# A change to a kernel

A Trainium2 kernel in Tile. Each change is traced through the code before it is run; then its result is given, and at the end why.

## The inputs

From the reference program:

~~~python
D_MODEL = 1024
BATCH = 1
SEQ = 512
DEPTH = 1
CHUNK = 64
N_META = 16
Q_BLOCK = 128
N_PAD = Q_BLOCK - N_META
PREFIX = N_PAD + N_META
MIX_WIDTH = D_MODEL
RET_HEADS = 4
RET_DV = (MIX_WIDTH // 2) // RET_HEADS
RET_DK = RET_DV // 2
FOX_HEADS = 8
FOX_DH = (MIX_WIDTH // 2) // FOX_HEADS
D_FF = 2816
CONV_W = 3
ROPE_BASE = 10000.0
EPS = 1e-6
NEG = -1e30
RET_QK = RET_HEADS * RET_DK
RET_V = RET_HEADS * RET_DV
FOX_W = FOX_HEADS * FOX_DH
SPLIT_POINTS = (RET_QK, 2 * RET_QK, 2 * RET_QK + RET_V, 2 * RET_QK + 2 * RET_V,
                2 * RET_QK + 2 * RET_V + FOX_W, 2 * RET_QK + 2 * RET_V + 2 * FOX_W,
                2 * RET_QK + 2 * RET_V + 3 * FOX_W)
IN_WIDTH = 2 * RET_QK + 2 * RET_V + 3 * FOX_W + FOX_HEADS
GRID_W = 64
CTX_LEN = 256
N_HEADS = 16
Q_RANK = 256
KV_RANK = 128
NOPE_DIM = 64
ROPE_DIM = 32
V_DIM = 64
ROPE_THETA = 10000.0
ATTN_SCALE = (NOPE_DIM + ROPE_DIM) ** -0.5
CONV_CH = D_MODEL
CONV_WIDTH = 31
CONV_HALF = CONV_WIDTH // 2
def setup_inputs(seed=0):
    out = dict(first_inputs(seed))
    for name, value in second_inputs(seed + 1).items():
        if name != "x":
            out[name + "_2"] = value
    return out
def setup_inputs(seed=0):
    import zlib
    import numpy as np
    out = dict(_drawn_inputs(seed))
    spreads = {}
    factors = {'ret_norm_g': 3.005,
     'conv_b': 2.776,
     'ctx_2': 3.897,
     'norm1_g_2': 6.185,
     'q_norm_g_2': 8.0,
     'kv_norm_g_2': 8.0,
     'conv_b_2': 42.561,
     'conv_ln_g_2': 27.794,
     'conv_ln_b_2': 51.421,
     'final_g_2': 8.187,
     'norm2_g_2': 4.949}
    for name, (base, spread) in spreads.items():
        noise = np.random.default_rng([zlib.crc32(name.encode()), seed]).standard_normal(out[name].shape)
        drawn = base * np.exp(spread * noise) if base else spread * noise
        out[name] = __import__('jax').numpy.asarray(drawn.astype(out[name].dtype))
    for name, factor in factors.items():
        out[name] = (out[name] * factor).astype(out[name].dtype)
    return out
~~~

## The kernel

This version passes the check below. Parts that the changes do not touch are left out, as marked.

~~~python
from contextlib import ExitStack
import numpy as np
import concourse.bass as bass
import concourse.tile as tile
from concourse import mybir
F32 = mybir.dt.float32
F32R = mybir.dt.float32r
BF16 = mybir.dt.bfloat16
F16 = mybir.dt.float16
I32 = mybir.dt.int32
U32 = mybir.dt.uint32
AF = mybir.ActivationFunctionType
ALU = mybir.AluOpType
AX = mybir.AxisListType
P = 128
D = 1024
KT = 8
SEQ = 512
NM = 16
NT = SEQ + NM
H1 = NT // 2
C0 = 12
NF = NT - C0
H2 = NF // 2
NCV = 15
EPS = 1e-6
NFF = 22
def f(ap):
    return ap.bitcast(F32)
class Kern:
    def __init__(self, ctx, tc, a, out):
        self.ctx, self.tc, self.nc, self.a, self.out = ctx, tc, tc.nc, a, out
        self.n = 0
        self.bg = []
        self.ssacc = {}
        self.pre = []
    def t(self, pool, shape, dt, tag, bufs=1):
        self.n += 1
        return pool.tile(shape, dt, tag=tag, name=f"{tag}_{self.n}", bufs=bufs)
    def setup(self):
        nc = self.nc
        ctx, tc = self.ctx, self.tc
        self.cp = ctx.enter_context(tc.tile_pool(name="cp", bufs=1))
        self.wp = ctx.enter_context(tc.tile_pool(name="wp", bufs=1))
        self.gp = ctx.enter_context(tc.tile_pool(name="gp", bufs=1))
        self.ident = self.const("ident", "c_ident")
        self.ones = self.t(self.cp, [P, P], F32, "ones")
        nc.vector.memset(self.ones, 1.0)
        self.zero = self.t(self.cp, [P, 8], F32, "zero")
        nc.vector.memset(self.zero, 0.0)
    def psum(self, stack, name, **tags):
        self.pp = stack.enter_context(self.tc.tile_pool(name=name, bufs=1, space=bass.MemoryType.PSUM))
        self.ptags = tags
    def pt(self, tag):
        banks, bufs = self.ptags[tag]
        return self.t(self.pp, [P, 512] if banks == 1 else [P, banks, 512], F32, "ps" + tag, bufs=bufs)
    def const(self, tag, name):
        src = self.a[name]
        t = self.t(self.cp, list(src.shape), src.dtype, tag)
        self.nc.sync.dma_start(t, src)
        return t
    def sub(self, eng, dst, x, hi):
        if eng == "pool":
            self.nc.gpsimd.tensor_tensor(dst, x, f(hi), op=ALU.subtract)
        else:
            self.nc.vector.tensor_tensor(dst, x, f(hi), op=ALU.subtract)
    def split(self, src, hi, lo, hi_eng="act", lo_eng="dve"):
        nc = self.nc
        if hi_eng == "act":
            nc.scalar.activation(hi, src, AF.Copy)
        else:
            nc.vector.tensor_copy(hi, src)
        self.sub(lo_eng, lo, src, hi)
    def prefetch(self, src, lo_eng="dve"):
        self.pre.append((src.tensor.name, src.offset, self.load_w(src, lo_eng, pre=True)))
    def load_w(self, src, lo_eng="dve", pre=False):
        if self.pre and not pre:
            name, off, w = self.pre.pop(0)
            assert (name, off) == (src.tensor.name, src.offset)
            return w
        n = 1
        for s in src.shape[1:]:
            n *= s
        assert n <= 1024
        raw = self.t(self.wp, [P, 1024], F32, "wraw", bufs=3)
        hi = self.t(self.wp, [P, 1024], F32R, "whi", bufs=2)
        lo = self.t(self.wp, [P, 1024], F32R, "wlo", bufs=2)
        shp = list(src.shape[1:])
        def v(t):
            t = t[:, :n]
            if len(shp) == 2:
                t = t.rearrange("p (a b) -> p a b", b=shp[1])
            return t
        self.nc.sync.dma_start(v(raw), src)
        self.split(raw[:, :n], hi[:, :n], lo[:, :n], lo_eng=lo_eng)
        return v(hi), v(lo)
    def mm3(self, outs, wh, wl, xh, xl, first, last):
        nc = self.nc
        for o, c in outs:
            nc.tensor.matmul(o, wh, xh[:, c], start=first, stop=False)
        for o, c in outs:
            nc.tensor.matmul(o, wh, xl[:, c], start=False, stop=False)
        for o, c in outs:
            nc.tensor.matmul(o, wl, xh[:, c], start=False, stop=last)
    def lin(self, outs, w, xh, xl, ks=None, first=True, last=True):
        wh, wl = w
        ks = ks if ks is not None else [(k, k) for k in range(wh.shape[1])]
        for i, (kw, kx) in enumerate(ks):
            self.mm3(outs, wh[:, kw], wl[:, kw], xh[:, kx], xl[:, kx],
                     first and i == 0, last and i == len(ks) - 1)
    def warm(self, fn):
        t = self.t(self.cp, [P, 1], F32, "warm")
        self.nc.scalar.activation(t, self.ones[:, :1], fn)
    def offs(self, n):
        m = 1 if n <= 512 else 2
        h = n // m
        o = [0] if h <= P else sorted(set(list(range(0, h - P + 1, P)) + [h - P]))
        return [(b, h * b, x, min(h, P)) for b in range(m) for x in o]
    def newton(self, pool, v, dst):
        nc = self.nc
        nc.scalar.activation(dst, v, AF.Sqrt)
        nc.vector.reciprocal(dst, dst)
        u = self.t(pool, [P, 8], F32, "nwu", bufs=2)[:v.shape[0], :v.shape[1]]
        nc.vector.tensor_tensor(u, v, dst, op=ALU.mult)
        nc.vector.scalar_tensor_tensor(u, u, -0.5, dst, op0=ALU.mult, op1=ALU.mult)
        nc.vector.scalar_tensor_tensor(dst, u, 1.5, dst, op0=ALU.add, op1=ALU.mult)
    def bank(self, pt, b):
        return pt[:, b] if len(pt.shape) == 3 else pt
    def ss_mm(self, ss, sq, first, last):
        o = self.offs(sq.shape[-1])
        rows, nb = o[0][3], len(o)
        c = self.bank(ss, 0)[:rows]
        if first:
            self.nc.tensor.matmul(c[:, :nb], self.ones[:, :rows], self.zero[:, :nb], start=True, stop=False)
        for i, (_, h, x, m) in enumerate(o):
            self.nc.tensor.matmul(c[:, i:i + 1], sq[:, h + x:h + x + m], self.ones[:, 0:1], start=False, stop=False)
        if last:
            self.nc.tensor.matmul(c[:, :nb], self.ones[:, :rows], self.zero[:, :nb], start=False, stop=True)
    def rstd_cols(self, ss, n, scale, pool):
        o = self.offs(n)
        v = self.t(pool, [P, 8], F32, "nwv", bufs=2)[:o[0][3], :len(o)]
        y = self.t(pool, [P, 8], F32, "nwy", bufs=2)[:o[0][3], :len(o)]
        self.nc.vector.tensor_scalar(v, self.bank(ss, 0)[:o[0][3], :len(o)], scale, EPS, op0=ALU.mult, op1=ALU.add)
        self.newton(pool, v, y)
        return y
    def row(self, dst, ps, y, n):
        nc = self.nc
        for i, (b, h, x, m) in enumerate(self.offs(n)):
            nc.tensor.matmul(self.bank(ps, b)[:, x:x + m], y[:, i:i + 1].to_broadcast([m, P]), self.ident[:m, :m],
                             start=True, stop=True)
        if n <= 512:
            nc.scalar.activation(dst, self.bank(ps, 0)[:, :n], AF.Copy)
        else:
            nc.scalar.activation(dst.rearrange("p (a b) -> p a b", a=2), ps[:, :, :n // 2], AF.Copy)
    def rstd(self, dst, ss, scale, pool):
        n = dst.shape[1]
        self.row(dst, ss, self.rstd_cols(ss, n, scale, pool), n)
    def ss_add(self, pool, ss, xk, k, n, gain=None, tag="sa", wd=NT):
        nc = self.nc
        w = xk.shape[-1]
        if k in (0, n - 1):
            sq = self.t(pool, [P, wd], F32, tag, bufs=2)[:, :w]
        else:
            sq = self.t(pool, [P, NT], F32, "nt", bufs=2)[:, :w]
        if gain is None:
            nc.scalar.activation(sq, xk, AF.Square)
        else:
            nc.scalar.activation(sq, xk, AF.Square, scale=gain)
        if k == 0:
            self.ssacc[tag] = sq
        elif k < n - 1:
            nc.vector.tensor_tensor(self.ssacc[tag], self.ssacc[tag], sq, op=ALU.add)
        if k == n - 2:
            self.ss_mm(ss, self.ssacc[tag], True, False)
        if k == n - 1:
            self.ss_mm(ss, sq, False, True)
    def norm_out(self, pool, x, rs, gain, hi, lo, bias=None, nk=KT):
        nc = self.nc
        n = x.shape[2]
        for k in range(nk):
            tmp = self.t(pool, [P, NT], F32, "nt", bufs=2)[:, :n]
            nc.vector.scalar_tensor_tensor(tmp, x[:, k], gain[:, k:k + 1], rs, op0=ALU.mult, op1=ALU.mult)
            if bias is None:
                self.split(tmp, hi[:, k], lo[:, k])
            else:
                nc.scalar.activation(hi[:, k], tmp, AF.Identity, bias=bias[:, k:k + 1])
                nc.vector.scalar_tensor_tensor(lo[:, k], tmp, bias[:, k:k + 1], f(hi[:, k]),
                                               op0=ALU.add, op1=ALU.subtract)
    def bg_run(self, n):
        for _ in range(n):
            if self.bg:
                self.bg.pop(0)()
# ... lines 193 to 201 left out
            def job(e, cb=cb, dst=dst):
                raw = self.t(self.wp, [P, 1024], F32, "wraw", bufs=3)
                nc.sync.dma_start(raw, a["w_mod"][e])
                scr = self.t(pool, [P, D], BF16, "scr")
                nc.vector.scalar_tensor_tensor(scr, raw, 1.0, cb, op0=ALU.mult, op1=ALU.mult,
                                               accum_out=dst[:, e:e + 1])
            for e in range(n):
                self.bg.append(lambda e=e, job=job: job(e))
    def block1(self):
# ... lines 211 to 220 left out
        ap = stack.enter_context(tc.tile_pool(name="attn", bufs=1))
        self.psum(stack, "psa", A=(2, 2), B=(1, 2), C=(2, 1))
        hT = self.t(self.gp, [P, KT, NT], F32, "X")
        ss = self.pt("A")
# ... lines 225 to 228 left out
        rs = self.t(ap, [P, NT], F32, "rs")
# ... lines 230 to 232 left out
        def h2(x):
            return x.rearrange("p (a b) -> p a b", a=2)
        def proj(src):
            w = self.load_w(src)
            pt = self.pt("C")
            self.lin([(pt[:, i, :H1], o2[i]) for i in range(2)], w, hh, hl)
            return pt[:, :, :H1]
# ... lines 240 to 279 left out
        ss = self.pt("C")
# ... lines 281 to 290 left out
        rs = self.t(self.cp, [P, NF], F32, "rsf")
# ... lines 292 to 296 left out
        fp = stack.enter_context(tc.tile_pool(name="ffn", bufs=1))
# ... lines 298 to 358 left out
    def ctx_load(self):
        t = self.t(self.gp, [P, KT, NT], F32, "X").rearrange("p a b -> p (a b)")
        h = self.t(self.gp, [P, KT * NT], F32R, "Z")
        def v(x, i):
            return x[:, KT * 256 * i:KT * 256 * (i + 1)].rearrange("p (a b) -> p a b", a=KT)
        cx = v(t, 0)
        self.nc.sync.dma_start(cx, self.a["ctxT"])
        return cx, v(h, 0), v(h, 1)
    def ctx_norm(self, pool, ctx):
        cx, ch, cl = ctx
        ss = self.pt("A")
        for k in range(KT):
            self.ss_add(pool, ss, cx[:, k], k, KT, tag="g")
        rs = self.t(pool, [P, 256], F32, "rc")
        self.rstd(rs, ss, 1.0 / D, pool)
        self.norm_out(pool, cx, rs, self.ac, ch, cl, bias=self.modc[:, 0:8])
    def ctx_proj(self, ctx):
        _, ch, cl = ctx
        self.ckr = self.t(self.cp, [P, 2, 256], F32, "ckr")
        for i, w in enumerate(("w2_ckv", "w2_kr")):
            pt = self.pt("A")
            self.lin([(pt[:, 0, :256], slice(0, 256))], self.load_w(self.a[w]), ch, cl)
            self.nc.scalar.activation(self.ckr[:, i], pt[:, 0, :256], AF.Copy)
# ... lines 382 to 425 left out
    def fox(self, ap, proj, h2, mh, ml, tt):
        nc, a = self.nc, self.a
        K = self
# ... lines 429 to 438 left out
            def __init__(s):
                s.qm = K.t(ap, [P, 8, 4], F32, "qm")
                s.km = K.t(ap, [P, 4, NM], F32, "km")
                nc.gpsimd.memset(s.qm, 0.0)
                s.q, s.k = {}, {}
# ... lines 444 to 463 left out
            def unit(s, p, hs, tp):
                h = 2 * p + hs
                r = slice(64 * hs, 64 * hs + 64)
                qh, ql = s.q[h]
                kh, kl = s.k[p]
                vh, vl = s.v
                nb = 2 * tp + 2
                pth = K.t(ap, [P, 4, 256], F32R, "u0", bufs=2)
                ptl = K.t(ap, [P, 4, 256], F32R, "u1", bufs=2)
                pmh = K.t(ap, [NM, 256], F32R, "pmh")
                pml = K.t(ap, [NM, 256], F32R, "pml")
                nc.gpsimd.memset(f(pth[:, nb - 1, :P]), 0.0)
                nc.gpsimd.memset(f(ptl[:, nb - 1, :P]), 0.0)
                for i2 in range(2):
                    i = 2 * tp + i2
                    c = NM + P * i
                    ns = c + P
                    sp = K.pt("A")
                    cols = [(0, 0, ns)] if ns <= 512 else [(0, 0, H1), (1, H1, H1)]
                    lg = [(sp[:, b, :w], slice(x, x + w)) for b, x, w in cols]
                    for o, x in lg:
                        nc.tensor.matmul(o, qh[:, c:c + P], kh[:, x], start=True, stop=False)
                    for o, x in lg:
                        nc.tensor.matmul(o, qh[:, c:c + P], kl[:, x], start=False, stop=False)
                    for o, x in lg:
                        nc.tensor.matmul(o, ql[:, c:c + P], kh[:, x], start=False, stop=False)
                    b, _, w = cols[-1]
                    nc.tensor.matmul(sp[:, b, w - P:w], identb, mask_b, start=False, stop=False)
                    for o, x in lg:
                        nc.tensor.matmul(o, selr[:, h:h + 1].to_broadcast([P, P]), K.cc[:, x], start=False, stop=True)
                    view = sp[:, :len(cols), :w]
                    mx = K.t(ap, [P, 1], F32, "mx", bufs=4)
                    nc.vector.tensor_reduce(mx, view, op=ALU.max, axis=AX.XY, negate=True)
                    pr = K.t(ap, [P, NT], F32, "pr", bufs=2)
                    sm = K.t(ap, [P, 1], F32, "smx", bufs=4)
                    nc.scalar.activation(pr[:, :ns].rearrange("p (a b) -> p a b", a=len(cols)), view, AF.Exp,
                                         bias=mx, accum_out=sm)
                    nc.vector.reciprocal(sm, sm)
                    nc.vector.tensor_scalar(pr[:, :ns], pr[:, :ns], sm, None, op0=ALU.mult)
                    tq = K.pt("B")
                    for j in range(i + 1):
                        cj = tt[j + 1][0]
                        nc.tensor.transpose(tq[:, j * P:j * P + P], pr[:, cj:cj + P], K.ident)
                    cs = slice(i2 * P, i2 * P + P)
                    K.split(tq[:, :(i + 1) * P].rearrange("p (a b) -> p a b", b=P), pth[:, :i + 1, cs], ptl[:, :i + 1, cs])
                    tm = K.pt("B")
                    nc.tensor.transpose(tm[:NM, :P], pr[:, :NM], K.ident)
                    K.split(tm[:NM, :P], pmh[:, cs], pml[:, cs])
                op = K.pt("B")[:, :256]
                vs = slice(P * p, P * p + P)
                for n_, (x, y) in enumerate(((vh, pmh), (vh, pml), (vl, pmh))):
                    nc.tensor.matmul(op, x[:NM, 0, vs], y, start=n_ == 0, stop=False)
                for j in range(nb):
                    for n_, (x, y) in enumerate(((vh, pth), (vh, ptl), (vl, pth))):
                        nc.tensor.matmul(op, x[:, j + 1, vs], y[:, j], start=False, stop=j == nb - 1 and n_ == 2)
                c = slice(4 + 256 * tp, 260 + 256 * tp)
                K.split(op[r], mh[r, 4 + p, c], ml[r, 4 + p, c])
            def meta(s):
                K.fox_meta(ap, s.qm, s.km, s.v[0], s.v[1], mh, ml)
# ... lines 523 to 537 left out
        cp = self.pt("B")
# ... lines 539 to 550 left out
        pt = self.t(ap, [P, 4], F32, "ptm")
# ... lines 552 to 564 left out
    def retention(self, ap, proj, vproj, h2, g_ret, mh, ml, tt):
# ... lines 566 to 576 left out
            nc.vector.tensor_tensor(h2(r1), x1, h2(cs["cq"]), op=ALU.mult)
# ... lines 578 to 582 left out
            nc.vector.tensor_tensor(h2(t2), x2, h2(cs["cq"]), op=ALU.mult)
# ... lines 584 to 587 left out
        sgm = self.t(ap, [P, 4, 4], F32, "sgm")
        def finish(o, n, sg, h):
            sq = self.t(ap, [P, 512], F32, "nt", bufs=2)[:, :n]
            nc.scalar.activation(sq, o, AF.Square)
            ss = self.pt("B")
            self.ss_mm(ss, sq, True, True)
            rs = self.t(ap, [P, 512], F32, "rs")[:, :n]
            self.rstd(rs, ss, 1.0 / P, ap)
            return rs
        def head(h):
# ... lines 598 to 629 left out
            for j in (0, 2, 3, 4, 1):
                cj, nj = tt[j]
                if j == 0:
                    pieces = [(0, C0, 4), (1, NM, 512)]
                else:
                    q0 = min(cj, NT - 256)
                    pieces = [(1, q0, NT - q0)]
                for b, q0, n in pieces:
                    sp = self.pt("B")[:nj, :n]
                    nc.tensor.matmul(sp, kst[:, cj:cj + nj], qhi[:, q0:q0 + n], start=True, stop=False)
                    nc.tensor.matmul(sp, kst[:, cj:cj + nj], qlo[:, q0:q0 + n], start=False, stop=True)
                    sd = self.t(ap, [P, 1024], F32, "u0", bufs=2)[:, :512]
                    if j == 0:
                        dd = dm[:, 0:4] if b == 0 else dm[:, 4:]
                    else:
                        d0 = P - (cj - q0)
                        dd = dt_[:, d0:d0 + n]
# ... lines 647 to 649 left out
                    sh = sh[:, :512]
                    self.split(sd[:nj, :n], sh[:nj, :n], sl[:nj, :n], lo_eng="pool")
                    o = op[:, 0, :4] if b == 0 else op[:, 1, q0 - NM:]
                    for n_, (x, y) in enumerate(((rvh, sh), (rvh, sl), (rvl, sh))):
                        nc.tensor.matmul(o, x[:nj, j, vs], y[:nj, :n], start=j == 0 and n_ == 0,
                                         stop=(j == 1 or b == 0) and n_ == 2)
            nc.scalar.activation(om[:, h], op[:, 0, :4], AF.Copy)
            prg = proj(a["w_rg"][h])
            sg = self.t(ap, [P, NT], F32, "pr", bufs=2)
            nc.scalar.activation(h2(sg), prg, AF.Silu)
            nc.gpsimd.tensor_copy(sgm[:, h], sg[:, C0:NM])
            o = op[:, 1]
            rs = finish(o, 512, None, h)
            nc.vector.scalar_tensor_tensor(rs, rs, g_ret[:, h:h + 1], sg[:, NM:], op0=ALU.mult, op1=ALU.mult)
            mx = self.t(ap, [P, 512], F32, "nt", bufs=2)
            nc.vector.tensor_tensor(mx, o, rs, op=ALU.mult)
            self.split(mx, mh[:, h, 4:], ml[:, h, 4:])
        return head
    def block2(self, res, r1, r2):
        nc, a, tc = self.nc, self.a, self.tc
        x = res[:, :, 4:NF]
        qg = self.const("qg", "q_norm_g")
        kg = self.const("kg", "kv_norm_g")
        cb = self.const("cb2", "conv_b_2")
        lng = self.const("lng", "conv_ln_g")
        lnb = self.const("lnb", "conv_ln_b")
        mod, modc = self.mod, self.modc
        inner = ExitStack()
        bi = inner.enter_context(tc.tile_pool(name="bi", bufs=1))
        self.psum(inner, "psb", A=(2, 2), B=(1, 2), C=(1, 1), F=(1, 1))
        cw = self.t(bi, [P, KT, 31], F32, "cw2")
        nc.sync.dma_start(cw, a["conv_w_2"])
        hh = self.t(self.gp, [P, KT, NT], F32R, "X")[:, :, :SEQ]
        hl = self.t(self.gp, [P, KT, NT], F32R, "Z")[:, :, :SEQ]
        KC = SEQ + 256
        kb = [self.t(bi, [P, 4, KC], F32R, f"kb{i}") for i in range(2)]
        pt0 = self.t(bi, [P, 12, 256], F32R, "pt0")
        self.norm_out(bi, x, r2, self.a1, hh, hl, bias=mod[:, 0:8])
        xs = self.xs_dram
        nc.scalar.dma_start(xs, x)
        yt = self.t(self.gp, [P, KT * NT], F32R, "Y")
        zs = self.zs_dram
        pts = [(pt0[:, :6], pt0[:, 6:]), (yt[:, 0:1536].rearrange("p (a b) -> p a b", a=6), yt[:, 1536:3072].rearrange("p (a b) -> p a b", a=6))]
        lat = slice(0, SEQ)
        def proj(src):
            w = self.load_w(src)
            pt = self.pt("A")
            self.lin([(pt[:, 0], lat)], w, hh, hl)
            return pt[:, 0]
        pl = proj(a["w2_ckv"])
        pc = self.ckr[:, 0]
        sq = self.t(bi, [P, KC], F32, "pr", bufs=3)
        nc.scalar.activation(sq[:, lat], pl, AF.Square)
        nc.scalar.activation(sq[:, SEQ:], pc, AF.Square)
        ss = self.pt("A")
        self.ss_mm(ss, sq, True, True)
        rs = self.t(bi, [P, KC], F32, "pr", bufs=3)
        self.rstd(rs, ss, 1.0 / P, bi)
        ckv = self.t(bi, [P, KC], F32, "ckv")
        nc.vector.scalar_tensor_tensor(ckv[:, lat], pl, kg[:, 0:1], rs[:, lat], op0=ALU.mult, op1=ALU.mult)
        nc.vector.scalar_tensor_tensor(ckv[:, SEQ:], pc, kg[:, 0:1], rs[:, SEQ:], op0=ALU.mult, op1=ALU.mult)
        ckh = self.t(bi, [P, KC], F32R, "ckh")
        ckl = self.t(bi, [P, KC], F32R, "ckl")
        self.split(ckv, ckh, ckl)
        c4 = self.t(bi, [P, SEQ], F32, "qh", bufs=2)
        nc.sync.dma_start(c4, a["c_c4"])
        s4 = self.t(bi, [P, SEQ], F32, "ql", bufs=2)
        nc.sync.dma_start(s4, a["c_s4"])
        pt = proj(a["w2_kr"])
        pt2 = proj(a["w2_krs"])
# ... lines 720 to 725 left out
        for i in range(2):
            for x_, r in ((0, slice(64, 128)), (1, slice(0, 64))):
                self.split(kr[r], kb[i][r, 2 * x_], kb[i][r, 2 * x_ + 1])
        cq = self.t(bi, [P, 2, SEQ], F32, "cq")
        ss = self.pt("B")
        for e in range(2):
            pt = proj(a["w2_cq"][e])
            nc.vector.tensor_copy(cq[:, e], pt)
            self.ss_add(bi, ss, cq[:, e], e, 2, tag="y", wd=SEQ + 30)
        rs = self.t(bi, [P, SEQ], F32, "rs")
        self.rstd(rs, ss, 1.0 / 256, bi)
        cqh = self.t(bi, [P, 2, SEQ], F32R, "cqh")
        cql = self.t(bi, [P, 2, SEQ], F32R, "cql")
        for e in range(2):
            nc.vector.scalar_tensor_tensor(cq[:, e], cq[:, e], qg[:, e:e + 1], rs, op0=ALU.mult, op1=ALU.mult)
            self.split(cq[:, e], cqh[:, e], cql[:, e])
        cse = [self.t(bi, [P, SEQ], F32, f"cs{x}") for x in range(2)]
        for x_ in range(2):
            nc.sync.dma_start(cse[x_], a["c_cs"][:, x_])
        taps = []
        def conv_g(ct):
            w = self.load_w(a["w2_conv"][8 + ct])
            pg = self.pt("F")
            self.lin([(pg, lat)], w, hh, hl)
            y = self.t(bi, [P, SEQ + 30], F32, "y", bufs=2)
            nc.gpsimd.memset(y[:, :15], 0.0)
            nc.gpsimd.memset(y[:, 15 + SEQ:], 0.0)
            nc.scalar.activation(y[:, 15:15 + SEQ], pg, AF.Sigmoid)
            ys[ct] = y
        def conv_a(ct):
            w = self.load_w(a["w2_conv"][ct])
            pa = self.pt("F")
            self.lin([(pa, lat)], w, hh, hl)
            y = ys[ct]
            nc.vector.tensor_tensor(y[:, 15:15 + SEQ], pa, y[:, 15:15 + SEQ], op=ALU.mult)
            zc = self.t(bi, [P, SEQ], F32, "z", bufs=2)
            zp = self.t(bi, [P, 2, SEQ], F32, "zp")
            def tap(i):
                for j in range(2 * i, min(2 * i + 2, NCV)):
                    if j == 0:
                        nc.vector.tensor_scalar(zc, y[:, :SEQ], cw[:, ct, 0:1], cb[:, ct:ct + 1], op0=ALU.mult, op1=ALU.add)
                    else:
                        nc.vector.scalar_tensor_tensor(zc, y[:, j:j + SEQ], cw[:, ct, j:j + 1], zc, op0=ALU.mult, op1=ALU.add)
                for j in range(NCV + 2 * i, min(NCV + 2 * i + 2, 31)):
                    zj = zp[:, 0] if j == NCV else zp[:, 1]
                    nc.gpsimd.tensor_tensor(zj, y[:, j:j + SEQ], cw[:, ct, j:j + 1].to_broadcast([P, SEQ]), op=ALU.mult)
                    if j > NCV:
                        nc.gpsimd.tensor_tensor(zp[:, 0], zp[:, 0], zj, op=ALU.add)
                if i == 7:
                    nc.gpsimd.tensor_tensor(zc, zc, zp[:, 0], op=ALU.add)
                    nc.gpsimd.dma_start(zs[:, ct], zc)
            for i in range(8):
                taps.append(lambda i=i: tap(i))
        def small_w(src, n, tag):
            raw = self.t(bi, [P, n], F32, tag + "r")
            nc.sync.dma_start(raw.rearrange("p (a b) -> p a b", b=src.shape[-1]) if len(src.shape) == 3 else raw, src)
            hi = self.t(bi, [P, n], F32R, tag + "h")
            lo = self.t(bi, [P, n], F32R, tag + "l")
            self.split(raw, hi, lo)
            return hi, lo
        vt = [self.t(bi, [P, 6, P], F32R, f"v{i}") for i in range(2)]
        qs = {}
        def prep_k(p):
            wkh, wkl = small_w(a["w2_uk"][p], P, "wk")
            pk = self.pt("A")
            o = [(pk[:, i, :384], slice(384 * i, 384 * i + 384)) for i in range(2)]
            self.mm3(o, wkh, wkl, ckh, ckl, True, True)
            for hs in range(2):
                r = slice(64 * hs, 64 * hs + 64)
                v = [kb[p % 2][r, 2 * hs + y].rearrange("p (a b) -> p a b", a=2) for y in range(2)]
                self.split(pk[r, :, :384], v[0], v[1])
        def prep(h):
            p, hs = h // 2, h % 2
            r = slice(64 * hs, 64 * hs + 64)
            wqh, wql = small_w(a["w2_uq"][h], 256, "wq")
            pq = self.pt("C")
            for e in range(2):
                self.mm3([(pq, lat)], wqh[:, e * P:e * P + P], wql[:, e * P:e * P + P],
                         cqh[:, e], cql[:, e], e == 0, e == 1)
            qf = self.t(bi, [P, NT], F32, "nt", bufs=2)[:, :SEQ]
            nc.vector.tensor_tensor(qf, pq, cse[hs], op=ALU.mult)
            qh = self.t(bi, [P, SEQ], F32R, "qh", bufs=2)
            ql = self.t(bi, [P, SEQ], F32R, "ql", bufs=2)
            self.split(qf, qh, ql)
            qs[h] = (qh, ql)
            if hs == 0:
                prep_k(p)
            wv = self.t(bi, [P, 64], F32, "wv", bufs=2)
            nc.sync.dma_start(wv, a["w2_uv"][p][:, r])
            pv = self.pt("C")
            for s_ in range(6):
                nc.tensor.matmul(pv[:, s_ * 64:s_ * 64 + 64], ckv[:, s_ * P:s_ * P + P], wv, start=True, stop=True)
            self.split(pv[:, :384].rearrange("p (a b) -> p a b", a=6), vt[hs][:, :, :64], vt[hs][:, :, 64:])
        def unit(h, qq):
            p, hs = h // 2, h % 2
            r = slice(64 * hs, 64 * hs + 64)
            qh, ql = qs[h]
            v = vt[hs]
            kh, kl = kb[p % 2][:, 2 * hs], kb[p % 2][:, 2 * hs + 1]
            pth, ptl = pts[qq]
            for i2 in range(2):
                c = (2 * qq + i2) * P
                sp = self.pt("A")
                o = [(sp[:, b, :384], slice(384 * b, 384 * b + 384)) for b in range(2)]
                self.mm3(o, qh[:, c:c + P], ql[:, c:c + P], kh, kl, True, True)
                view = sp[:, :, :384]
                mx = self.t(bi, [P, 1], F32, "mx", bufs=4)
                nc.vector.tensor_reduce(mx, view, op=ALU.max, axis=AX.XY, negate=True)
                pr = self.t(bi, [P, KC], F32, "pr", bufs=3)
                sm = self.t(bi, [P, 1], F32, "smx", bufs=4)
                nc.scalar.activation(pr.rearrange("p (a b) -> p a b", a=2), view, AF.Exp, bias=mx, accum_out=sm)
                nc.vector.reciprocal(sm, sm)
                nc.vector.tensor_scalar(pr, pr, sm, None, op0=ALU.mult)
                cs_ = slice(i2 * P, i2 * P + P)
                for b in range(2):
                    tp = self.pt("B")[:, :384]
                    for j in range(3):
                        nc.tensor.transpose(tp[:, j * P:j * P + P], pr[:, (3 * b + j) * P:(3 * b + j + 1) * P],
                                            self.ident)
                    jj = slice(3 * b, 3 * b + 3)
                    self.split(tp.rearrange("p (a b) -> p a b", a=3), pth[:, jj, cs_], ptl[:, jj, cs_])
                fill(1, i2)
            op = self.pt("C")[:, :256]
            for s_ in range(6):
                nc.tensor.matmul(op, v[:, s_], pth[:, s_], start=s_ == 0, stop=s_ == 5)
                if s_ < 5:
                    nc.tensor.matmul(op[:64], v[:, s_, :64], ptl[:, s_], start=False, stop=False)
                if s_ == 0:
                    nc.tensor.matmul(op[:64], v[:, 5, :64], ptl[:, 5], start=False, stop=False)
            cq_ = slice(256 * qq, 256 * qq + 256)
            rc = self.t(bi, [P, 256], F32, "rc", bufs=2)
            nc.scalar.activation(rc[r], op[64:], AF.Copy)
            nc.vector.tensor_tensor(rc[r], op[:64], rc[r], op=ALU.add)
            nc.sync.dma_start(self.ao_dram[r, p, cq_], rc[r])
        def gate(e):
            w = self.load_w(a["w2_gate"][e], lo_eng="pool")
            pg = self.pt("F")
            self.lin([(pg, lat)], w, hh, hl)
            sg = self.t(bi, [P, NT], F32, "nt", bufs=2)[:, :SEQ]
            nc.scalar.activation(sg, pg, AF.Copy)
            nc.scalar.dma_start(self.sg_dram[:, e], sg)
        ys = {}
        jobs = []
        for ct in range(8):
            jobs += [lambda ct=ct: conv_g(ct), lambda ct=ct: conv_a(ct), lambda ct=ct: gate(2 * ct),
                     lambda ct=ct: gate(2 * ct + 1)]
        def fill(nt, nj):
            for q, n in ((taps, nt), (jobs, nj)):
                for _ in range(n):
                    if q:
                        q.pop(0)()
        prep(0)
        fill(0, 2)
        for h in range(16):
            unit(h, 0)
            if h + 1 < 16:
                prep(h + 1)
            unit(h, 1)
        fill(99, 99)
        inner.close()
        self.prefetch(a["w2_omla"][0])
        bc = inner.enter_context(tc.tile_pool(name="bc", bufs=1))
        self.psum(inner, "psc", A=(1, 6), B=(1, 2))
        ma = self.t(bc, [P, KT, SEQ], F32, "ma")
        z = self.t(self.gp, [P, KT, NT], F32, "Y")[:, :, :SEQ]
        nc.gpsimd.dma_start(z, zs)
        ss = self.pt("B")
        for k in range(KT):
            nc.tensor.matmul(ss, self.ones, z[:, k], start=k == 0, stop=k == KT - 1)
        aoh = self.t(self.gp, [P, KT, NT], F32R, "X")[:, :, :SEQ]
        aol = self.t(self.gp, [P, KT, NT], F32R, "Z")[:, :, :SEQ]
        for k in range(KT):
            xe = self.t(bc, [P, SEQ], F32, "xe", bufs=3)
            nc.sync.dma_start(xe, self.ao_dram[:, k])
            self.split(xe, aoh[:, k], aol[:, k])
        mu = self.t(bc, [P, SEQ], F32, "mu")
        nc.scalar.activation(mu, ss, AF.Copy, scale=1.0 / D)
        ss = self.pt("B")
        for k in range(KT):
            nc.vector.tensor_tensor(z[:, k], z[:, k], mu, op=ALU.subtract)
            self.ss_add(bc, ss, z[:, k], k, KT)
        rs = self.t(bc, [P, SEQ], F32, "rs")
        self.rstd(rs, ss, 1.0 / D, bc)
        yh = self.t(bc, [P, KT, SEQ], F32R, "yh")
        yl = self.t(bc, [P, KT, SEQ], F32R, "yl")
        for k in range(KT):
            tmp = self.t(bc, [P, NT], F32, "nt", bufs=2)[:, :SEQ]
            nc.vector.tensor_tensor(tmp, z[:, k], rs, op=ALU.mult)
            nc.scalar.activation(tmp, tmp, AF.Silu, scale=lng[:, k:k + 1], bias=lnb[:, k:k + 1])
            self.split(tmp, yh[:, k], yl[:, k], lo_eng="pool")
        def gated(g, e, w_, parts):
            sg = self.t(bc, [P, SEQ], F32, "sg", bufs=2)
            nc.sync.dma_start(sg, self.sg_dram[:, 8 * g + e])
            nc.scalar.activation(sg, sg, AF.Sigmoid)
            w = self.load_w(a[w_][e])
            py = self.pt("A")
            for i, (xh, xl) in enumerate(parts):
                n = xh.shape[1]
                self.lin([(py, lat)], w, xh, xl, ks=[(n * i + k, k) for k in range(n)], first=i == 0,
                         last=i == len(parts) - 1)
            return py, sg
        for e in range(KT):
            py, sg = gated(0, e, "w2_omla", [(aoh, aol)])
            nc.vector.tensor_tensor(ma[:, e], py, sg, op=ALU.mult)
        mh = self.t(bc, [P, KT, SEQ], F32R, "mh")
        ml = self.t(bc, [P, KT, SEQ], F32R, "ml")
        self.warm(AF.Sqrt)
        for e in range(KT):
            py, sg = gated(1, e, "w2_pw", [(yh, yl)])
            m = self.t(bc, [P, SEQ], F32, "m", bufs=2)
            nc.vector.tensor_tensor(m, py, sg, op=ALU.mult)
            nc.vector.tensor_tensor(m, m, ma[:, e], op=ALU.add)
            self.split(m, mh[:, e], ml[:, e])
        ss = self.pt("B")
        x2 = self.t(self.gp, [P, KT, NT], F32, "Y")[:, :, :SEQ]
        for e in range(KT):
            w = self.load_w(a["w2_out"][e])
            xe = self.t(bc, [P, SEQ], F32, "xe", bufs=3)
            nc.sync.dma_start(xe, xs[:, e])
            nc.vector.scalar_tensor_tensor(xe, xe, self.g_fin[:, e:e + 1], r1, op0=ALU.mult, op1=ALU.mult)
            pt = self.pt("A")
            self.lin([(pt, lat)], w, mh, ml)
            nc.vector.scalar_tensor_tensor(x2[:, e], pt, mod[:, 16 + e:17 + e], xe, op0=ALU.mult, op1=ALU.add)
            self.ss_add(bc, ss, x2[:, e], e, KT)
        self.prefetch(a["w2_pq"][0])
        self.prefetch(a["w2_pq"][1])
        rs = self.t(self.cp, [P, NF], F32, "rsg")[:, :SEQ]
        self.rstd(rs, ss, 1.0 / D, bc)
        inner.close()
        return x2, rs
    def dump(self, h, l, pool):
        nc = self.nc
        for k in range(KT):
            t = self.t(pool, [P, SEQ], F32, "dump", bufs=2)
            nc.vector.tensor_tensor(t, f(h[:, k]), f(l[:, k]), op=ALU.add)
            nc.sync.dma_start(self.out[:, k * SEQ:(k + 1) * SEQ], t)
    def route(self, pa, h2h, h2l, gd, fill):
        nc, a = self.nc, self.a
        lat = slice(0, SEQ)
        TG = 8
        TB = 64
        iob = self.t(pa, [P, 16], F32, "io16")
        nc.gpsimd.dma_start(iob, a["c_iota16"])
        iof = self.t(pa, [P, P], F32, "iof")
        nc.gpsimd.dma_start(iof, a["c_iota"])
        ior = self.t(pa, [P, P, TG], F16, "ior")
        nc.gpsimd.tensor_copy(ior, iof[:, :, None].to_broadcast([P, P, TG]))
        best = self.t(pa, [P, 4, 8, 16], F32, "best")
        ee = [self.t(pa, [P, 4, 8, 16], F32, f"e{x}") for x in range(2)]
        def top16(src, n, v, ix, tag):
            s2 = self.t(pa, [P, n], F32, tag, bufs=2)
            nc.vector.max(v[:, 0:8], src)
            nc.vector.max_index(ix[:, 0:8], v[:, 0:8], src)
            nc.vector.match_replace(s2, v[:, 0:8], src, -3.0e38)
            nc.vector.max(v[:, 8:16], s2)
            nc.vector.max_index(ix[:, 8:16], v[:, 8:16], s2)
        for h in range(8):
            tv, tif = [], []
            for p in range(2):
                w = self.load_w(a["w2_pq"][2 * h + p], lo_eng="pool")
                sk = self.t(pa, [P, P], F32, "sk", bufs=2)
                nc.sync.dma_start(sk, a["sub_keys"][2 * h + p])
                pt = self.pt("Q")
                self.lin([(pt, lat)], w, h2h, h2l)
# ... lines 990 to 1049 left out
        for tb in range(SEQ // TB):
            gs = self.t(pa, [P, P * TB], F32, "gs", bufs=2).rearrange("p (a b) -> p a b", b=TB)
            for tg in range(0, TB, TG):
                c = slice(tb * TB + tg, tb * TB + tg + TG)
                def bc(x):
                    return x[:, None, c].to_broadcast([P, P, TG])
                if tg % 32 == 0:
# ... lines 1057 to 1076 left out
    def peer(self, x, rs):
# ... lines 1078 to 1080 left out
        gd = nc.dram_tensor("g_dram", [8, P, P, 64], F32, kind="Internal").ap()
        sd = nc.dram_tensor("s_dram", [P, P, SEQ], F32, kind="Internal").ap()
        NSP = self.nsp
        stack = ExitStack()
        pa = stack.enter_context(tc.tile_pool(name="pa", bufs=1))
# ... lines 1086 to 1088 left out
        self.norm_out(pa, x, rs, self.a2, h2h, h2l, bias=self.mod[:, 24:32])
# ... lines 1090 to 1093 left out
        def ucol(pool, j):
            w = self.load_w(a["w2_u"][j], lo_eng="pool" if j < NSP else "dve")
            pt = self.pt("U")
            self.lin([(pt, lat)], w, h2h, h2l)
            s = self.t(pool, [P, SEQ], F32, "s", bufs=2)
            nc.scalar.activation(s, pt, AF.Gelu)
            return s
        todo = list(range(NSP))
        def fill(n):
            for _ in range(n):
                if todo:
                    j = todo.pop(0)
                    nc.scalar.dma_start(sd[j], ucol(pa, j))
# ... lines 1107 to 1110 left out
        pb = stack.enter_context(tc.tile_pool(name="pb", bufs=1))
        self.psum(stack, "pse", U=(1, 3), V=(1, 4), N=(1, 1))
        acc = self.t(pb, [P, KT, SEQ], F32, "acc")
        GJ = 4
        ss = self.pt("N")
# ... lines 1116 to 1149 left out
        rs = self.t(pb, [P, SEQ], F32, "rs")
# ... lines 1151 to 1155 left out
def wtile(w, m=P):
    k, e = w.shape
    return np.ascontiguousarray(w.reshape(k // P, P, e // m, m).transpose(2, 1, 0, 3))
def wcols(w):
    k, e = w.shape
    return np.ascontiguousarray(w.reshape(k // P, P, e).transpose(1, 0, 2))
def cols(v):
    return np.ascontiguousarray(v.reshape(-1, P).T)
def consts():
# ... lines 1165 to 1181 left out
    c["c_rep"] = np.tile(np.eye(NM, dtype=np.float32), (1, 8))
# ... lines 1183 to 1190 left out
    ang = np.tile(ang, (4, 1))
# ... lines 1192 to 1203 left out
def consts2():
# ... lines 1205 to 1210 left out
    ss = np.concatenate([-np.sin(ar), np.sin(ar), -np.sin(ac), np.sin(ac)], 1).T.astype(np.float32)
    c["c_c4"] = np.tile(cc, (4, 1))
    c["c_s4"] = np.tile(ss, (4, 1))
# ... lines 1214 to 1217 left out
def prep2(x, o):
# ... lines 1219 to 1236 left out
    o["w2_kr"] = wcols(np.tile(kr, (1, 4)))
    o["w2_krs"] = wcols(np.tile(kr[:, swap], (1, 4)))
    o["w2_cq"] = wtile(w[:, :256])
    o["w2_conv"] = wtile(w[:, 416:416 + 2048])
    o["w2_gate"] = wtile(w[:, 416 + 2048:])
    uq = x["w_uq_2"][0].reshape(256, 16, 96)
    nope, rope = uq[:, :, :64], uq[:, :, 64:]
# ... lines 1244 to 1249 left out
    o["w2_uv"] = np.ascontiguousarray(ukv[:, :, :, 64:].reshape(P, 8, P).transpose(1, 0, 2))
    o["w2_omla"] = wtile(x["w_o_mla_2"][0])
    o["w2_pw"] = wtile(x["w_pw_2"][0])
    o["w2_out"] = wtile(x["w_out_2"][0])
    o["w2_pq"] = wtile(x["w_pq_2"][0])
# ... lines 1255 to 1262 left out
def prep(x):
    x = {k: np.asarray(v) for k, v in x.items()}
    o = consts()
    h = np.concatenate([x["meta_tokens"], x["x"][0]], 0)
    o["hT"] = np.ascontiguousarray(h.T.reshape(KT, P, NT).transpose(1, 0, 2))
    o["attn_norm_g"] = cols(x["attn_norm_g"][0])
    o["ret_norm_g"] = cols(x["ret_norm_g"][0])
    o["ffn_norm_g"] = cols(x["ffn_norm_g"][0])
    o["final_norm_g"] = cols(x["final_norm_g"])
    o["fox_forget_b"] = np.ascontiguousarray(x["fox_forget_b"].reshape(8, 1))
    o["conv_w"] = np.ascontiguousarray(x["conv_w"][0].reshape(3, NFF, P).transpose(2, 1, 0))
    o["conv_b"] = cols(x["conv_b"][0])
    w = x["w_in"][0]
    rq, rk, rv, rg, fq, fk, fv, ff = np.split(w, [256, 512, 1024, 1536, 2048, 2560, 3072], axis=1)
    def halves(m):
        return np.ascontiguousarray(m.reshape(D, 4, 2, 32).transpose(0, 2, 1, 3).reshape(D, 256))
    o["w_rq"] = wtile(halves(rq))
    o["w_rk"] = wtile(halves(rk))
    o["w_rv"] = wcols(rv)
    o["w_rg"] = wtile(rg)
    o["w_fq"] = wtile(fq)
    o["w_fk"] = wtile(fk)
    o["w_fv"] = wcols(fv)
    o["w_ff"] = wcols(ff)
    o["w_out"] = wtile(x["w_out"][0])
    o["w_up"] = wtile(x["w_up"][0])
    o["w_down"] = wtile(x["w_down"][0])
    prep2(x, o)
    return o
def program(tc, a, out, dbg=None):
    with ExitStack() as ctx:
        k = Kern(ctx, tc, a, out)
        k.dbg = dbg
        k.setup()
        k.xs_dram = tc.nc.dram_tensor("xs_dram", [P, KT, SEQ], F32, kind="Internal").ap()
        k.sg_dram = tc.nc.dram_tensor("sg_dram", [P, 16, SEQ], F32, kind="Internal").ap()
        k.ao_dram = tc.nc.dram_tensor("ao_dram", [P, KT, SEQ], F32, kind="Internal").ap()
        k.zs_dram = tc.nc.dram_tensor("zs_dram", [P, KT, SEQ], F32, kind="Internal").ap()
        r = k.block1()
        if dbg == "mid":
            res, r1, r2 = r
            x = res[:, :, 4:NF]
            for kk in range(KT):
                tc.nc.vector.scalar_tensor_tensor(x[:, kk], x[:, kk], k.g_fin[:, kk:kk + 1], r1, op0=ALU.mult, op1=ALU.mult)
            tc.nc.sync.dma_start(out.rearrange("p (a b) -> p a b", a=KT), x)
            return
        r = k.block2(*r)
        if dbg == "attn":
            return
        k.nsp = 40
        k.peer(*r)
def kernel(**inputs):
# ... lines 1315 to 1318 left out
    aps = {k: nc.dram_tensor(k, v.shape, mybir.dt.from_np(v.dtype), kind="ExternalInput").ap()
           for k, v in arrays.items()}
    out = nc.dram_tensor("out_0_dram", [P, KT * SEQ], F32, kind="ExternalOutput").ap()
# ... lines 1322 to 1327 left out
~~~

## The check

Each version is built for the chip and then run in the instruction-level simulator with its race detector on. The run must end, and the outputs must be finite and agree with the reference within bounds. A version can fail by a data race, a semaphore race, a deadlock, NaN or inf, wrong values, a read of memory that it has not written, or a refusal by the build. The simulator fills memory that was never written with NaN and refuses most reads of bytes that still belong to an earlier tile. Tile gives a tile its slot at its first write; tiles of one tag take their slots in the order in which the code first writes them, while other ready work may be reordered; a deadlock over slots is found when the kernel is built. The race detector takes semaphore waits and drains, with what follows from them, as order. Queue order serves between TensorE's matmuls and transposes, except in the row-tile case below; on another engine it does not order a compute instruction's write after an earlier compute instruction's read, whatever the distance. It also counts as data races, when nothing orders them, two engines on one PSUM bank and 32-partition quadrant, reads included; two matmuls from different row tiles of one tiling mode into one bank and quadrant; and two Pool instructions in which different Q7 cores both read or both write the same 16 partitions, the cores being counted from each operand's start partition. A wait on an engine's compute instruction covers its earlier compute instructions. Most reads of SBUF or PSUM bytes last written under another tensor's name are refused, padding included.

## Change 1, to the kernel above

~~~diff
--- before.py
+++ after.py
@@ -23,6 +23,8 @@
 NF = NT - C0
 H2 = NF // 2
 NCV = 15
+NGA = 2
+NGB = 3
 EPS = 1e-6
 NFF = 22
 def f(ap):
@@ -683,13 +685,11 @@
         hl = self.t(self.gp, [P, KT, NT], F32R, "Z")[:, :, :SEQ]
         KC = SEQ + 256
         kb = [self.t(bi, [P, 4, KC], F32R, f"kb{i}") for i in range(2)]
-        pt0 = self.t(bi, [P, 12, 256], F32R, "pt0")
         self.norm_out(bi, x, r2, self.a1, hh, hl, bias=mod[:, 0:8])
         xs = self.xs_dram
         nc.scalar.dma_start(xs, x)
-        yt = self.t(self.gp, [P, KT * NT], F32R, "Y")
-        zs = self.zs_dram
-        pts = [(pt0[:, :6], pt0[:, 6:]), (yt[:, 0:1536].rearrange("p (a b) -> p a b", a=6), yt[:, 1536:3072].rearrange("p (a b) -> p a b", a=6))]
+        z = self.t(self.gp, [P, KT, NT], F32, "Y")[:, :, :SEQ]
+        pts = [self.t(bi, [P, 12, 256], F32R, f"pt{i}") for i in range(2)]
         lat = slice(0, SEQ)
         def proj(src):
             w = self.load_w(src)
@@ -758,7 +758,7 @@
             self.lin([(pa, lat)], w, hh, hl)
             y = ys[ct]
             nc.vector.tensor_tensor(y[:, 15:15 + SEQ], pa, y[:, 15:15 + SEQ], op=ALU.mult)
-            zc = self.t(bi, [P, SEQ], F32, "z", bufs=2)
+            zc = z[:, ct]
             zp = self.t(bi, [P, 2, SEQ], F32, "zp")
             def tap(i):
                 for j in range(2 * i, min(2 * i + 2, NCV)):
@@ -773,7 +773,10 @@
                         nc.gpsimd.tensor_tensor(zp[:, 0], zp[:, 0], zj, op=ALU.add)
                 if i == 7:
                     nc.gpsimd.tensor_tensor(zc, zc, zp[:, 0], op=ALU.add)
-                    nc.gpsimd.dma_start(zs[:, ct], zc)
+                    if ct == 0:
+                        nc.gpsimd.tensor_copy(zsum, zc)
+                    else:
+                        nc.gpsimd.tensor_tensor(zsum, zsum, zc, op=ALU.add)
             for i in range(8):
                 taps.append(lambda i=i: tap(i))
         def small_w(src, n, tag):
@@ -822,7 +825,7 @@
             qh, ql = qs[h]
             v = vt[hs]
             kh, kl = kb[p % 2][:, 2 * hs], kb[p % 2][:, 2 * hs + 1]
-            pth, ptl = pts[qq]
+            pth, ptl = pts[qq][:, :6], pts[qq][:, 6:]
             for i2 in range(2):
                 c = (2 * qq + i2) * P
                 sp = self.pt("A")
@@ -857,18 +860,20 @@
             nc.scalar.activation(rc[r], op[64:], AF.Copy)
             nc.vector.tensor_tensor(rc[r], op[:64], rc[r], op=ALU.add)
             nc.sync.dma_start(self.ao_dram[r, p, cq_], rc[r])
-        def gate(e):
-            w = self.load_w(a["w2_gate"][e], lo_eng="pool")
-            pg = self.pt("F")
+        def gate(e, lo="pool", tag="F"):
+            w = self.load_w(a["w2_gate"][e], lo_eng=lo)
+            pg = self.pt(tag)
             self.lin([(pg, lat)], w, hh, hl)
             sg = self.t(bi, [P, NT], F32, "nt", bufs=2)[:, :SEQ]
             nc.scalar.activation(sg, pg, AF.Copy)
             nc.scalar.dma_start(self.sg_dram[:, e], sg)
         ys = {}
+        zsum = self.t(self.cp, [P, NF], F32, "rsg")[:, :SEQ]
         jobs = []
         for ct in range(8):
-            jobs += [lambda ct=ct: conv_g(ct), lambda ct=ct: conv_a(ct), lambda ct=ct: gate(2 * ct),
-                     lambda ct=ct: gate(2 * ct + 1)]
+            jobs += [lambda ct=ct: conv_g(ct), lambda ct=ct: conv_a(ct)]
+            jobs += [lambda: gate(gates.pop(0)), (lambda: gate(gates.pop(0))) if ct < NGA else (lambda: None)]
+        gates = list(range(16))
         def fill(nt, nj):
             for q, n in ((taps, nt), (jobs, nj)):
                 for _ in range(n):
@@ -876,43 +881,39 @@
                         q.pop(0)()
         prep(0)
         fill(0, 2)
+        fill(4, 2)
         for h in range(16):
             unit(h, 0)
             if h + 1 < 16:
                 prep(h + 1)
             unit(h, 1)
         fill(99, 99)
-        inner.close()
-        self.prefetch(a["w2_omla"][0])
-        bc = inner.enter_context(tc.tile_pool(name="bc", bufs=1))
-        self.psum(inner, "psc", A=(1, 6), B=(1, 2))
-        ma = self.t(bc, [P, KT, SEQ], F32, "ma")
-        z = self.t(self.gp, [P, KT, NT], F32, "Y")[:, :, :SEQ]
-        nc.gpsimd.dma_start(z, zs)
+        while len(gates) > NGB:
+            gate(gates.pop(0), "dve", "CF"[len(gates) % 2])
+        ln = self.t(bi, [P, 2, SEQ], F32, "cq")
+        mu = ln[:, 0]
         ss = self.pt("B")
-        for k in range(KT):
-            nc.tensor.matmul(ss, self.ones, z[:, k], start=k == 0, stop=k == KT - 1)
-        aoh = self.t(self.gp, [P, KT, NT], F32R, "X")[:, :, :SEQ]
-        aol = self.t(self.gp, [P, KT, NT], F32R, "Z")[:, :, :SEQ]
-        for k in range(KT):
-            xe = self.t(bc, [P, SEQ], F32, "xe", bufs=3)
-            nc.sync.dma_start(xe, self.ao_dram[:, k])
-            self.split(xe, aoh[:, k], aol[:, k])
-        mu = self.t(bc, [P, SEQ], F32, "mu")
+        nc.tensor.matmul(ss, self.ones, zsum, start=True, stop=True)
         nc.scalar.activation(mu, ss, AF.Copy, scale=1.0 / D)
         ss = self.pt("B")
         for k in range(KT):
             nc.vector.tensor_tensor(z[:, k], z[:, k], mu, op=ALU.subtract)
-            self.ss_add(bc, ss, z[:, k], k, KT)
-        rs = self.t(bc, [P, SEQ], F32, "rs")
-        self.rstd(rs, ss, 1.0 / D, bc)
+            self.ss_add(bi, ss, z[:, k], k, KT, tag="y", wd=SEQ + 30)
+        rsz = self.t(self.cp, [P, NF], F32, "rsg")[:, :SEQ]
+        self.rstd(rsz, ss, 1.0 / D, bi)
+        while gates:
+            gate(gates.pop(0), "dve", "CF"[len(gates) % 2])
+        inner.close()
+        bc = inner.enter_context(tc.tile_pool(name="bc", bufs=1))
+        self.psum(inner, "psc", A=(1, 6), B=(1, 2))
+        ma = self.t(bc, [P, KT, SEQ], F32, "ma")
         yh = self.t(bc, [P, KT, SEQ], F32R, "yh")
         yl = self.t(bc, [P, KT, SEQ], F32R, "yl")
         for k in range(KT):
             tmp = self.t(bc, [P, NT], F32, "nt", bufs=2)[:, :SEQ]
-            nc.vector.tensor_tensor(tmp, z[:, k], rs, op=ALU.mult)
+            nc.vector.tensor_tensor(tmp, z[:, k], rsz, op=ALU.mult)
             nc.scalar.activation(tmp, tmp, AF.Silu, scale=lng[:, k:k + 1], bias=lnb[:, k:k + 1])
-            self.split(tmp, yh[:, k], yl[:, k], lo_eng="pool")
+            self.split(tmp, yh[:, k], yl[:, k])
         def gated(g, e, w_, parts):
             sg = self.t(bc, [P, SEQ], F32, "sg", bufs=2)
             nc.sync.dma_start(sg, self.sg_dram[:, 8 * g + e])
@@ -925,13 +926,19 @@
                          last=i == len(parts) - 1)
             return py, sg
         for e in range(KT):
-            py, sg = gated(0, e, "w2_omla", [(aoh, aol)])
+            py, sg = gated(1, e, "w2_pw", [(yh, yl)])
             nc.vector.tensor_tensor(ma[:, e], py, sg, op=ALU.mult)
         mh = self.t(bc, [P, KT, SEQ], F32R, "mh")
         ml = self.t(bc, [P, KT, SEQ], F32R, "ml")
         self.warm(AF.Sqrt)
+        aoh = self.t(self.gp, [P, KT, NT], F32R, "X")[:, :, :SEQ]
+        aol = self.t(self.gp, [P, KT, NT], F32R, "Z")[:, :, :SEQ]
+        for k in range(0, KT, 2):
+            xe = self.t(self.wp, [P, 1024], F32, "wraw", bufs=3).rearrange("p (a b) -> p a b", a=2)
+            nc.sync.dma_start(xe, self.ao_dram[:, k:k + 2])
+            self.split(xe, aoh[:, k:k + 2], aol[:, k:k + 2])
         for e in range(KT):
-            py, sg = gated(1, e, "w2_pw", [(yh, yl)])
+            py, sg = gated(0, e, "w2_omla", [(aoh, aol)])
             m = self.t(bc, [P, SEQ], F32, "m", bufs=2)
             nc.vector.tensor_tensor(m, py, sg, op=ALU.mult)
             nc.vector.tensor_tensor(m, m, ma[:, e], op=ALU.add)
@@ -1297,7 +1304,6 @@
         k.xs_dram = tc.nc.dram_tensor("xs_dram", [P, KT, SEQ], F32, kind="Internal").ap()
         k.sg_dram = tc.nc.dram_tensor("sg_dram", [P, 16, SEQ], F32, kind="Internal").ap()
         k.ao_dram = tc.nc.dram_tensor("ao_dram", [P, KT, SEQ], F32, kind="Internal").ap()
-        k.zs_dram = tc.nc.dram_tensor("zs_dram", [P, KT, SEQ], F32, kind="Internal").ap()
         r = k.block1()
         if dbg == "mid":
             res, r1, r2 = r
~~~

### Trace

1. The hunks, in order.
 - Constants NGA=2 and NGB=3.
 - block2 setup: `pt0`, `yt` and `zs` go. `z` takes gp tag Y as F32, and `pts` becomes two bi tiles pt0 and pt1.
 - conv_a: `zc = z[:, ct]` replaces bi tag z (bufs=2).
 - Tap 7: the DMA to `zs` goes; Pool accumulates `zsum`.
 - unit: pth and ptl are slices of `pts[qq]`.
 - gate: gains `lo` and `tag` parameters.
 - `zsum`, in cp tag rsg, and `gates` are new; the gate entries of the jobs list change.
 - `fill(4, 2)` is added before the heads.
 - After the heads: gates on banks C/F, `ln` in tag cq, one mean matmul, variance with tag y, and `rsz` in rsg. Then `inner.close()`. The omla prefetch goes.
 - yh/yl split uses DVE. The pw loop comes first. aoh/aol load through wraw in four pairs, then the omla loop.
 - program: `zs_dram` goes.

2. Tag Y. The old `yt` took Y after `norm_out` and `nc.scalar.dma_start(xs, x)`. The new `z` is first written at tap 0 of ct=0, after both. If `x` sits in Y, its last printed reads are those two, so the slot comes free. Later `x2` takes Y; its first write follows the last read of z, `tensor_tensor(tmp, z[:, k], rsz...)`. No circular wait arises.

3. Is every slice of z written before it is read? Tap j=0 is a `tensor_scalar` over all 512 columns of `z[:, ct]`. DVE then reads and writes the slice, and Pool adds zp at i=7. All eight ct need 64 taps. The reads use the same name, `z`.

4. The schedule, by hand. `fill(0, 2)` runs conv_g(0) and conv_a(0), adding 8 taps. `fill(4, 2)` runs taps 0 to 3 and two gates. Unit u then pops two taps and job 4+u.
 - conv_a(1) is job 5, so u=1; by then 4+4=8 taps have run.
 - conv_a(4) is job 17, u=13: 4+28=32 taps.
 - conv_a(7) is job 29, u=25: 4+52=56 taps.
 Each zp tile (bufs=1) is therefore finished before the next one is first written. The y tiles alternate between two slots, each last read before its reuse. Taps 56 to 63 run in units 26 to 29.

5. Gates. ct 0 and 1 give two each and ct 2 to 7 give one: 10. Six remain. `while len(gates) > NGB` runs three, and the last loop three: 16 in all, each index once. The order of pops is 0..15, so `sg_dram[:, e]` is complete before `gated`. In `"CF"[len(gates) % 2]` the pop is evaluated first, with lengths 5, 4, 3 and then 2, 1, 0; both tags are declared (1,1). With lo="dve" the operands of `sub` are SBUF only.

6. zsum. At ct=0 tap 7, Pool copies zc, now complete; at ct>0 it adds. The closure name `zsum` is bound before the first tap call. Both Pool operands start at partition 0, so each core stays on its own 16 partitions. No operand is in PSUM. After ct=7, zsum holds the sum over ct, and `matmul(ss, self.ones, zsum)` sums partitions in fp32 with 512 columns, one bank. It equals the old eight-matmul sum apart from rounding.

7. Tag rsg (one slot). zsum's last reader is that matmul. `rsz` is first written by the Copy in `row`, after the variance that depends on mu. rsz is last read in the yh loop, and the final `rs` follows. Could r1, read late in `scalar_tensor_tensor(xe, xe, self.g_fin..., r1...)`, occupy rsg? That would make zsum wait for ever. The allocations of r1 and r2 are in left-out lines of block1; the printed one there is rsf. This cannot be decided from print and is not assumed.

8. Tag cq: the old cq is last read in the cqh/cql split, long before `ln` is written. Only `ln[:, 0]` is written or read. Tag y in `ss_add`: k=0 and k=7 take the two slots, k=1..6 use bi nt. The last y tiles are read by taps 56 to 63, all emitted earlier. `ssacc["y"]` is reset at k=0. `wd=SEQ+30` matches the tag.

9. PSUM. mu's ss and the variance ss use B's two slots. `ss_mm` opens the bank with a zero matmul at start=True and the others accumulate, which is the page's rule for first_mm. `row` overwrites after `rstd_cols` has read, and Tile orders that. mu is read out before slot reuse. No second engine meets these banks unordered.

10. pts: each tile is [P,12,256]; pth takes 0..5, ptl 6..11. The two i2 trips write both 128-column halves for six j, so `pth[:, s_]` is full before the matmuls read it.

11. Space. bi gains 12,288 bytes for pt1 and loses 4,096 for z: +8,192. Printed bi tags: cw2 992, kb 24,576, pt 24,576, pr 9,216, ckv/ckh/ckl 9,216, qh/ql 8,192, cq 4,096, rs 2,048, cqh/cql 8,192, cs 4,096, y 4,336, zp 4,096, wk 1,536, wq 3,072, wv 512, v 6,144, nt 4,224, rc 2,048. That is 121,168. gp has 50,688 and wp 28,672, giving 200,528. ident, ones, zero, ckr, rsf and rsg add 7,264: 207,792 against about 212,992. Some 5,200 bytes are left for small columns and for whatever the left-out kr lines and cp constants take. Tight, and the total cannot be completed.

12. Removed prefetch: `load_w` asserts on the next popped entry. With the omla prefetch gone, `pre` is empty during the gates and `gated`, so no assertion fires. The w2_pq prefetches still come after the last w2_out load.

13. aoh/aol. X and Z are last read, as hh/hl, by the final gates, emitted before. xe is a [P,2,512] view of a wraw tile, 1,024 elements, filled fully by the sync DMA of `ao_dram[:, k:k+2]`. All 16 heads wrote r, p for p=0..7 in both column halves. The four wraw tiles fall between load_w tiles, each released by its split; none waits on a later one. DRAM order is a dependency that Tile tracks.

14. Swapped loops. g=1 pairs with w2_pw and (yh, yl), g=0 with w2_omla and (aoh, aol); `m` is the sum of the same two products. ma is written for every e before it is added. The bc pool opens after `inner.close()`, so it reuses bi's bytes only behind releases. z and rsz lie outside both.

15. Weighing. No fault follows from the printed lines. The riskiest new access is zsum in rsg, closed against rsz by `matmul(ss, self.ones, zsum)` preceding the write, but open against the unseen r1. Second is the 8 KiB growth of bi. Either would show at the build. The forecast is that the version passes.

Verdict before the run: it passes the check (chance of passing: 76 in 100).

### Result

The version passed the check.

## Why change 1 passed

A near version produced NaN or inf:

~~~text
NonfiniteError: sg_dram has 65536 nan elements, 100%
~~~

From that version to this one (the hunks that bear on the fault; 5 others are left out):

~~~diff
--- before.py
+++ after.py
@@ -24,5 +24,6 @@
 H2 = NF // 2
 NCV = 15
-NGA = 3
+NGA = 2
+NGB = 3
 EPS = 1e-6
 NFF = 22
@@ -863,7 +861,7 @@
             nc.vector.tensor_tensor(rc[r], op[:64], rc[r], op=ALU.add)
             nc.sync.dma_start(self.ao_dram[r, p, cq_], rc[r])
-        def gate(e):
-            w = self.load_w(a["w2_gate"][e], lo_eng="pool")
-            pg = self.pt("F")
+        def gate(e, lo="pool", tag="F"):
+            w = self.load_w(a["w2_gate"][e], lo_eng=lo)
+            pg = self.pt(tag)
             self.lin([(pg, lat)], w, hh, hl)
             sg = self.t(bi, [P, NT], F32, "nt", bufs=2)[:, :SEQ]
@@ -891,25 +889,28 @@
             unit(h, 1)
         fill(99, 99)
+        while len(gates) > NGB:
+            gate(gates.pop(0), "dve", "CF"[len(gates) % 2])
+        ln = self.t(bi, [P, 2, SEQ], F32, "cq")
+        mu = ln[:, 0]
+        ss = self.pt("B")
+        nc.tensor.matmul(ss, self.ones, zsum, start=True, stop=True)
+        nc.scalar.activation(mu, ss, AF.Copy, scale=1.0 / D)
+        ss = self.pt("B")
+        for k in range(KT):
+            nc.vector.tensor_tensor(z[:, k], z[:, k], mu, op=ALU.subtract)
+            self.ss_add(bi, ss, z[:, k], k, KT, tag="y", wd=SEQ + 30)
+        rsz = self.t(self.cp, [P, NF], F32, "rsg")[:, :SEQ]
+        self.rstd(rsz, ss, 1.0 / D, bi)
+        while gates:
+            gate(gates.pop(0), "dve", "CF"[len(gates) % 2])
         inner.close()
         bc = inner.enter_context(tc.tile_pool(name="bc", bufs=1))
         self.psum(inner, "psc", A=(1, 6), B=(1, 2))
         ma = self.t(bc, [P, KT, SEQ], F32, "ma")
-        z = self.t(self.gp, [P, KT, NT], F32, "Y")[:, :, :SEQ]
-        nc.gpsimd.dma_start(z, zs)
-        ss = self.pt("B")
-        nc.tensor.matmul(ss, self.ones, zsum, start=True, stop=True)
-        mu = self.t(bc, [P, SEQ], F32, "mu")
-        nc.scalar.activation(mu, ss, AF.Copy, scale=1.0 / D)
-        ss = self.pt("B")
-        for k in range(KT):
-            nc.vector.tensor_tensor(z[:, k], z[:, k], mu, op=ALU.subtract)
-            self.ss_add(bc, ss, z[:, k], k, KT)
-        rs = self.t(bc, [P, SEQ], F32, "rs")
-        self.rstd(rs, ss, 1.0 / D, bc)
         yh = self.t(bc, [P, KT, SEQ], F32R, "yh")
         yl = self.t(bc, [P, KT, SEQ], F32R, "yl")
         for k in range(KT):
             tmp = self.t(bc, [P, NT], F32, "nt", bufs=2)[:, :SEQ]
-            nc.vector.tensor_tensor(tmp, z[:, k], rs, op=ALU.mult)
+            nc.vector.tensor_tensor(tmp, z[:, k], rsz, op=ALU.mult)
             nc.scalar.activation(tmp, tmp, AF.Silu, scale=lng[:, k:k + 1], bias=lnb[:, k:k + 1])
             self.split(tmp, yh[:, k], yl[:, k])
~~~

The easiest place to break was the gate count. `gates` holds 16 entries, but the queued jobs pop only 10: two each for ct 0 and 1 (`if ct < NGA`), one each for the other six. The rest run only because `while len(gates) > NGB:` pops three and `while gates:` pops the last three, before `inner.close()`. So every `sg_dram[:, e]` is written before `gated` loads it.

The near version has `NGA = 3` and neither loop. Its jobs pop 3*2 + 5 = 11 gates, so slices 11 to 15 are never stored. `gated(1, e, ...)` loads `sg_dram[:, 8 * g + e]`; e = 0, 1, 2 find data, and e = 3 reads slice 11. One slice is 128 * 512 = 65,536 elements, all unwritten, which fits "65536 nan elements, 100%". The message does not print the slice, so 11 is likely, from the order of the code. The deciding rule is the check's: memory never written holds NaN, and each slice needs a store before its load. Lowering NGA alone would leave six slices missing (not run).

On a chip. No chip run of this version is shown, and a pass in the simulator leaves that open.

The trace in hindsight. The forecast was right. Step 5 decided it: 10 + 3 + 3 gates, "16 in all, each index once", recounted and correct, though step 15 ranked other risks above it.

Step 11: "add 7,264" is 7,232 in the unpadded bytes used for the other tags (512 + 512 + 32 + 2,048 + 2,064 + 2,064); the total becomes 207,760, leaving 5,232. The figure 7,264 appears only if rsf and rsg are padded to 2,080, while y was left unpadded.

Step 7's doubt about r1 in rsg and step 11's open space total rested on left-out lines; the pass settles both for the build. Step 2's remark on `x` in Y was conditional in the same way.

To carry over. When jobs change from fixed indices to popping a shared list, count the pops over all loops against the list length, and check that the remainder is drained before the first load of what the jobs store.
